# Two-layer delta-net and attention model with PEER expert lookup

A Trainium2 kernel in raw Bass, and a series of changes to it. Each change is traced through the code, then its result is given.

The kernel runs eight tile-layer pairs of 128 tokens: projections, short convolution, a gated delta rule, differential attention, then a PEER lookup. `PLAN` interleaves the expert work of the current and earlier pairs into named places of the current one. The pool queue gathers expert rows into the 15-slot `ring`; the vector engine dots the "U" rows, the scalar engine spreads coefficients into `wv`, and the tensor engine sums the "V" rows, four to a `rows_v` call, into `accs`. The sync queue streams weight pieces, and four PSUM work banks rotate between the tensor engine and the engines that empty them. Hand-counted semaphores such as `usedU`, `usedV`, `w_used`, `row_in`, `full` and `free` order all of it.

## The inputs

The reference program's inputs, by name, type and shape:

~~~text
x: float32 [1, 512, 1024]
rel_bias: float32 [32, 4]
attn_norm: float32 [2, 1024]
w_in: float32 [2, 1024, 3592]
gdn_conv: float32 [2, 4, 1536]
gdn_a_log: float32 [2, 4]
gdn_dt_bias: float32 [2, 4]
gdn_out_norm: float32 [2, 128]
sc_conv: float32 [2, 3, 256]
diff_q_norm: float32 [2, 32]
diff_k_norm: float32 [2, 32]
diff_lambda: float32 [2, 4, 32]
diff_subln: float32 [2, 64]
w_out: float32 [2, 1024, 1024]
ffn_norm: float32 [2, 1024]
peer_wq: float32 [2, 1024, 2048]
peer_keys: float32 [2, 8, 2, 128, 128]
peer_u: float32 [2, 16384, 1024]
peer_v: float32 [2, 16384, 1024]
~~~

## The kernel

This version passes the check below. Parts that the changes do not touch are left out, as marked.

~~~python
import math
from contextlib import ExitStack
import concourse.bass as bass
import numpy as np
from concourse import mybir
P = 128
D = 1024
SEQ = 512
DEPTH = 2
TILES = SEQ // P
PAIRS = DEPTH * TILES
KC = D // P
EPS = 1e-6
GH = 4
TAPS = 4
SC_TAPS = 3
IN_W = 3592
C_Z, C_B, C_A, C_SC, C_DQ, C_DV = 1536, 2048, 2052, 2056, 2824, 3336
BLK = IN_W // 8
BUCKETS = 32
MASK_ROW = BUCKETS
ROWS_OH = 64
MASKED = -1e30
GW = 1024
STRIP = 512
STRIP_IN = 640
EXPERTS = 16384
TOPK = 16
PH = 8
K = PH * TOPK
UNIT = 4
HALF = K // 2
NV = HALF // UNIT
SLOTS = 15
HELD = (('wq', 0, 0), ('wq', 0, 2), ('wq', 0, 4), ('wq', 0, 6), ('wq', 1, 0), ('wq', 1, 2), ('wq', 1, 4), ('wq', 1, 6))
LEVELS = 7
WSLOTS = 4
PG, PA, P_CW, P_SW, P_ON, P_QG, P_SUB, P_NA, P_DT, P_LAM = 0, 1024, 1032, 1080, 1086, 1214, 1278, 1342, 1346, 1350
P_W = 1351
MODE = ("solo", "follow") + ("lead", "follow") * 3
FRONT = {0: (0,), 2: (2, 3), 4: (4, 5), 6: (6, 7)}
BACK = {0: (1,)}
TAILS = {t: (t,) for t in range(PAIRS)}
def front_of(t):
    return FRONT.get(t, ())
def back_of(t):
    return BACK.get(t, ())
WIDE = 2
PIECES = 8
PIECE = KC // PIECES * WIDE * 512
def blocks_of(g):
    return range(WIDE * g, WIDE * g + WIDE)
def banks_of(kind, g, who):
    return [f"{kind}{b}.{k}" for k in who for b in blocks_of(g)]
def score_parts(t):
    return ((0,), (1,)) if t == 0 else ((0, 1),)
def order_of_banks(t):
    front, out = front_of(t), []
    out += [f"nT{i}.{k}" for k in front for i in range(2)]
    out += banks_of("pj", 0, front) + banks_of("pj", 1, front)
    out += [f"xT{i}.{t}" for i in range(3)]
    out += banks_of("pj", 2, front) + banks_of("pj", 3, front)
    out += [f"{n}.{t}" for n in
            ["sT0", "sT1", "gcum", "grow"]
            + ["cN0", "cN1", "cN2", "qhT", "khT", "kbT", "kk", "qk", "qgT", "X0"]
            + [f"{n}{m}" for m in range(1, LEVELS - 1) for n in ("X", "D", "DT")] + ["dT", "X6", "DT6"]
            + ["wT", "vn", "oo", "sn", "lg00", "lg01", "yT", "lg10", "lg11"]
            + [n for h in range(2) for n in (f"aT{h}", f"lg{h+2}0", f"lg{h+2}1", f"pv{h}")] + ["aT2", "pv2", "aT3", "pv3", "zT"]]
    tails = TAILS[t]
    out += banks_of("op", 0, tails)
    out += [f"mT{i}.{k}" for k in tails for i in range(2)]
    for part in score_parts(t):
        for g in part:
            out += banks_of("wq", g, tails)
        out += [f"{n}{i}.{k}" for k in tails for n in ("qT", "sc") for g in part for i in blocks_of(g)]
    out += [f"nT{i}.{k}" for k in back_of(t) for i in range(2)]
    out += [n for g in range(4) for n in banks_of("pj", g, back_of(t))]
    return out
# ... lines 79 to 84 left out
    if back_of(t):
        out += [("pj", g, back_of(t)) for g in range(4)]
    return out
BANKS = 4
WEIGHTS = [(t, kind, g, who) for t in range(PAIRS) for kind, g, who in weights_of(t)]
FIRST_ITEM = {(kind, g, k): PIECES * i for i, (t, kind, g, who) in enumerate(WEIGHTS) for k in who}
PRODUCT = {banks_of(kind, g, who)[-1]: PIECES * i + PIECES for i, (t, kind, g, who) in enumerate(WEIGHTS)}
HELD_AT = {}
for _i, (_t, _kind, _b, _who) in enumerate(WEIGHTS):
    for _p in range(PIECES):
        if (_kind, _b, _p) in HELD:
            HELD_AT[PIECES * _i + _p] = HELD.index((_kind, _b, _p))
EARLY = 5 * PIECES
def buffers():
    loads, arrives, last, count, turn = {}, {}, {}, {}, 0
    for i in range(PIECES * len(WEIGHTS)):
        layer, kept = WEIGHTS[i // PIECES][3][0] // TILES, False
        if i in HELD_AT:
            b = WSLOTS + HELD_AT[i]
            kept = last.get(b, -1) in HELD_AT and WEIGHTS[last[b] // PIECES][3][0] // TILES == layer
        elif i < EARLY:
            b = i % (WSLOTS + len(HELD))
        else:
            b, turn = turn % WSLOTS, turn + 1
        if not kept:
            loads[i], count[b] = (b, last.get(b)), count.get(b, 0) + 1
        arrives[i], last[b] = (b, 16 * count[b]), i
    return loads, arrives
LOADS, ARRIVES = buffers()
ALL_BANKS = [n for t in range(PAIRS) for n in order_of_banks(t)]
BANK = {n: (i % BANKS, i // BANKS + 1) for i, n in enumerate(ALL_BANKS)}
FULL = {}
_seen = [0] * BANKS
for _i, _n in enumerate(ALL_BANKS):
    _seen[_i % BANKS] += _n not in PRODUCT
    FULL[_n] = _seen[_i % BANKS]
TIMES = {"mx_ready": LEVELS, "eg_ready": 3, "gate_arg": 2, "g_ready": 2, "lg_ready": 8, "exp_ready": 8, "attn_ready": 4,
         "gates_arg": 2, "gates_exp": 2, "gelu_ready": 2, "gated": 2, "coef_ready": 2, "idx_ready": 2, "idxR_ready": 2}
def nth(name, k, i=1):
    return TIMES.get(name, 1) * k + i
SELECT = ""
PLAN = {
    0: 'sc:N r4:U r5:U r6:UU r7:U r8:UU r9:UUU r10:U r13:U r14:U r15:U r16:U r18:UU r19:U r20:U',
    1: 'n0:UUUUUUUUU n1:UUUU pj1:UU pj2:U pj3:UUUU xT:UUUUU pj4:R pj5:UUU pj6:UUUUUUU pj7:UU cN:UU kbT:UUUUUU X0:GCU L1:UU L2:UUV L3:UV L4:UVU L5:RUUU L6:UUUUU wT:UUUU vn:VUU sn:V y:UV at1:V at3:V pv3:UUUUU op1:UUUUUU wq0:UUUUUUUUUUUUUUUUU wq1:UU wq2:UUUU wq3:UUUU sc:UUGU r2:CV r3:V r4:V r5:V r6:VV r9:V r12:V r14:V r15:NVU r18:VV r19:V r20:VR',
    2: 'n0:UU n1:UUUUUUUUUUUUUU pj0:UUU pj1:UUVU pj2:UUUUUU pj3:UUUUVUUUUUUUUUUU xT:UUUUUUU pj5:UUUUUUUU pj6:UUUUU pj7:UUUUUU cN:UUVUV kbT:GVU X0:UV L1:UUV L2:UUUU L3:UV L4:UUV L5:UV L6:CUUUUS wT:UUV vn:UUUU sn:V y:VU at1:V at2:UV at3:V pv3:UUU op0:UUU op1:VUUURUUU nm:V wq0:UUUUUUUU wq1:UUUUUU wq2:UU wq3:UUU r2:N r3:V r4:VV r5:VVG r9:C r10:V r11:V r13:V r14:V r15:UUU r16:V r17:V r18:V r20:U turn:U',
    3: 'n0:UUVU pj3:UU xT:URV pj4:V pj6:U pj7:UU conv:VUU cN:UUV kbT:UUUUVUUUUU X0:UV L1:UVUUUUU L2:VUUUUUUU L3:U L4:UUUUUUUU L5:UUVUUUUU L6:UUUV wT:UVUUUUUUUU vn:SUGU sn:C y:UUUVV at1:V at2:UVVR at3:UUUU pv3:UUUVUU op0:UUU op1:UUUUUU wq0:UUUUUUU wq1:UU wq2:UUUUUUUU wq3:UUUUUUUUUUUUU sc:UUUUU r0:V r2:VVV r6:V r7:V r9:VVV r11:GV r13:C r15:V r17:V r19:VV r20:N turn:U',
    4: 'n0:UU n1:UUUUUUU pj0:UUUUUUUUUUUU pj1:UUUUUUUUUUU pj2:UUUUUUUUUUUUUUU pj3:UUU xT:UUU pj4:UUUUUUU pj5:UUUUUUUUU pj6:UUUUUUU pj7:GVUU conv:VU cN:VU kbT:VV X0:URV L1:UUU L2:V L3:V L4:V L5:VU L6:VUU wT:UCUUUVUUS vn:VUUUUU sn:UU y:UUVV at1:UV at2:V at3:UU pv3:U op0:UU op1:VV wq0:UUUUUUU wq1:U wq2:UU wq3:UUUU sc:URUUUU r1:V r3:NV r4:G r5:V r6:V r7:VVC r9:VV r12:VV r14:U r17:UUV r18:VUU r19:UUU r20:V r21:V turn:U',
    5: 'n0:V n1:U pj0:UUUUU pj2:UUUUU pj3:UUU xT:UV pj4:UUU pj5:U pj6:VUU pj7:U conv:RU cN:UUUVV kbT:VUUUU X0:UUUUV L1:UUU L2:VUUUU L3:UUVU L4:UUU L5:UU L6:UUUUVUV wT:GUUS vn:CUUUU sn:UV y:UUUUVUUV pv3:UUUUUUU op0:UUUUUUUUUUU op1:UUUVVU wq0:UUUUUUUUUUUUUUUUUU wq1:UUU wq2:UUUUU wq3:UUU sc:U r4:VV r6:V r9:VV r10:VV r12:GV r13:R r14:CV r16:V r17:V r18:VN r19:V r21:V turn:U',
    6: 'n0:V n1:UUUUUUUUUUU pj0:UUUUU pj1:RVU pj2:UUUUUUUU pj3:UUUUUU xT:UUUUUUUUU pj4:UUUU pj5:UUU pj6:UUUUUU pj7:UUUUUUUU cN:VUV kbT:V X0:VUV L1:GUU L2:UVUUU L3:UV L4:V L5:VUU L6:CUVU wT:VUUSU vn:UVUU sn:V y:UV at1:V at2:UV at3:U pv3:UUUUUUU op0:UUUU op1:UUUUUU wq0:UUU wq1:UUUUUUUUU wq2:UUUUU wq3:UUUUUUUUU sc:VU r2:VV r3:VV r5:R r6:V r9:GVV r10:V r12:V r13:N r14:U r15:C r16:VUVV r19:U turn:U',
    7: 'n0:UUU n1:VU pj1:U pj2:UV pj3:UUUUUUUU pj4:VU pj5:UUU pj6:UU pj7:VUUU conv:VUUUUU cN:UUV kbT:UUUVUU X0:R L1:UUUUUUUUV L2:VUUU L3:V L4:UUUV L5:UVVUUUUUU L6:UUU wT:UUUU vn:GUUUU sn:CV y:SUUUV at1:VVV at2:UVV at3:U pv3:UUUV op0:UUUU op1:UUUUUUVUU nm:UU wq0:UUUU wq1:UUUUUUUUU wq2:UUUUUUUUU wq3:UVU sc:UUV r0:V r1:UVUU r2:UVUV r4:VURU r5:G r6:VUUCV r8:VVN r9:VV r10:VUVUUUUU r11:UU r12:UUUUUURU r13:UUUUV r14:UUVUU r15:UUUUVU r16:UUVUUU r17:UUVUUUUUU r18:UU r19:VUUVUUUUUU r20:UUV r21:UUUUUUUUUUUU turn:UUUUUU',
    8: 'end:UUUUUUUGUVUCVUUSUVUUVUUUUUVURUVVUVVVUUVUVUUUUUVVUUUUVUUUUUUUUUUUUUUUVUUUUGUUUUCVVVVVVVVVVVSVVVVVV',
}
def schedule():
    out, row = {}, 0
    per_tile = {"U": K, "V": 2 * NV, "R": 2, "G": 2, "C": 2, "S": 1, "N": 1}
    n = dict.fromkeys(per_tile, 0)
    for t in range(PAIRS + 1):
        out[t] = []
        for part in PLAN[t].split():
            where, kinds = part.split(":")
            for kind in kinds:
                out[t].append((where, kind, n[kind] // per_tile[kind], n[kind] % per_tile[kind], row))
                n[kind] += 1
                row += {"U": 1, "V": UNIT}.get(kind, 0)
    assert all(n[k] == PAIRS * per_tile[k] for k in n), n
    return out
ORDER = schedule()
ROWS = [(kind, k, n) for t in ORDER for _, kind, k, n, _ in ORDER[t] for _ in range({"U": 1, "V": UNIT}.get(kind, 0))]
QUARTER = P // UNIT
WBUFS = 4
AHEAD = 2
def build(nc, x, rel_bias, attn_norm, w_in, gdn_conv, gdn_a_log, gdn_dt_bias, gdn_out_norm, sc_conv, diff_q_norm,
          diff_k_norm, diff_lambda, diff_subln, w_out, ffn_norm, peer_wq, peer_keys, peer_u, peer_v,
          bucket_onehot, out, strip_scr, keys_scr, par_scr, proj_scr):
    f32, i32, u32 = mybir.dt.float32, mybir.dt.int32, mybir.dt.uint32
    ALU = mybir.AluOpType
    ACT = mybir.ActivationFunctionType
    AX = mybir.AxisListType.X
    ctx = ExitStack()
    with ctx:
        def sb(name, cols, dt=f32):
            return ctx.enter_context(nc.sbuf_tensor(name, [P, cols], dt))
        def sem(name):
            return ctx.enter_context(nc.semaphore(name))
        hbuf = sb("hbuf", TILES * D)
        ring = sb("ring", SLOTS * D)
        held = sb("held", len(HELD) * PIECE)
# ... lines 172 to 193 left out
        work = [ctx.enter_context(nc.psum_tensor(f"work{b}", [P, 512], f32)) for b in range(BANKS)]
        accs = ctx.enter_context(nc.psum_tensor("accs", [P, D], f32))
        n2U = ctx.enter_context(nc.psum_tensor("n2U", [P, D], f32))
        acc = [accs[:, 512 * c:512 * c + 512] for c in range(2)]
        idle = acc + [n2U[:, 512 * c:512 * c + 512] for c in range(2)]
        S = {n: sem(n) for n in (
# ... lines 200 to 220 left out
        def v3(ap, b, c):
            return ap.rearrange("p (b c) -> p b c", b=b, c=c)
        def rep(ap, axis, n):
            s = list(ap.shape)
            return ap.unsqueeze(axis).to_broadcast(s[:axis] + [n] + s[axis:])
        def layer(j):
            return j // TILES
        def cut(ap, size, i):
            return ap[:, i * size:(i + 1) * size]
        conv_x, conv_y, sT, xs = ar[:, 0:1572], ar[:, 1572:3108], ar[:, 3108:3876], ar[:, 0:260]
# ... lines 231 to 239 left out
        def best_of(k):
            return raw(k)[:, 2816:2944]
        second = projB[:, 0:D]
        ssq, var, sd, rstd = small[:, 0:16], small[:, 16:32], small[:, 32:48], small[:, 48:64]
        beta, xa, g, ga1, ga2 = small[:, 64:68], small[:, 68:72], small[:, 72:76], small[:, 76:80], small[:, 80:84]
        gc, gl, eg, egl, ed, gdif = small[:, 84:88], small[:, 88:92], small[:, 92:96], small[:, 96:100], small[:, 100:104], small[:, 104:108]
        lmax, lneg, lsum, lrec = small[:, 108:116], small[:, 116:124], small[:, 124:132], small[:, 132:140]
        lcoef, gsum = small[:, 140:144], small[:, 146:154]
        grec = small[:, 154:162]
        hist, shist, iota16 = small[:, 162:198], small[:, 198:202], small[:, 202:218]
        w_in_d = w_in.rearrange("l (k p) n -> l p k n", p=P)
        w_out_d = w_out.rearrange("l (k p) n -> l p k n", p=P)
        wq_d = peer_wq.rearrange("l (k p) n -> l p k n", p=P)
        uT = peer_u.rearrange("l e d -> (l e) d")
        vT = peer_v.rearrange("l e d -> (l e) d")
        def wslot(i, n):
            deep, b = KC // PIECES, ARRIVES[i][0]
            buf = cut(wring, PIECE, b) if b < WSLOTS else cut(held, PIECE, b - WSLOTS)
            return buf[:, 0:deep * n].rearrange("p (k n) -> p k n", k=deep)
        def piece_in(i):
            b, count = ARRIVES[i]
            return (wrow + held_in)[b], count
        def steps(step):
            for t in range(PAIRS):
                step(t)
            step(PAIRS)
        def raw(k):
            return (proj, projB)[k % 2]
        def n2(k):
            return n2A
        def mixed(k, kc):
            return nT[:, kc * P:(kc + 1) * P]
        def normed(k, kc):
            return nT[:, kc * P:(kc + 1) * P]
        def par_of(l):
            return (par[:], par1)[l]
        def halves(ap, c):
            return ap[:, HALF * c:HALF * c + HALF].rearrange("p (j q) -> p q j", q=UNIT)
        def quarter(i):
            return slice(QUARTER * i, QUARTER * i + QUARTER)
        def columns(c, o):
            return slice(HALF * c + NV * o, HALF * c + NV * o + NV)
        def row_count(row):
            return 16 * (row // SLOTS + 1)
        def first_columns(k, c):
            return k == 0 and c == 0
        def keys_wide(k):
            return P * (k % TILES + 1)
        block = ctx.enter_context(nc.Block())
        @block.sync
        def _(sp):
            h3, x3 = hbuf[:].rearrange("p (t d) -> p t d", t=TILES), x[0].rearrange("(t p) d -> p t d", p=P)
            sp.dma_start(h3[:, 0:1], x3[:, 0:1]).then_inc(pro_load, 16)
            sp.dma_start(par[:, PA:PA + KC], attn_norm[0].rearrange("(k p) -> p k", p=P), allow_slow_non_contiguous=True).then_inc(pro_gain, 16)
            sp.dma_start(bucket_of[0:ROWS_OH], bucket_onehot).then_inc(pro_bias, 16)
            sp.dma_start(bias_of[0:BUCKETS], rel_bias).then_inc(pro_bias, 16)
            def tables():
                sp.wait_ge(pro_act, 8)
                for h in range(4):
                    sp.dma_start(strip_scr[h][:, 0:STRIP_IN], keys_out[:, h * GW:h * GW + STRIP_IN]).then_inc(pro_scr, 16)
                sp.wait_ge(pro_scr, 16 * 4)
                for h in range(4):
                    src = strip_scr[h].rearrange("p n -> (p n)")[127:127 + P * (GW - 1)].rearrange("(p n) -> p n", n=GW - 1)[:, 0:STRIP]
                    sp.dma_start(strip[:, h * STRIP:(h + 1) * STRIP], src).then_inc(pro_strip, 16)
                sp.wait_ge(pro_done, 1)
                sp.wait_ge(pro_ffn, 32)
                sp.dma_start(par_scr[1], par1).then_inc(pro_scr, 16)
                sp.wait_ge(pro_keyT, 8)
                for l in range(DEPTH):
                    sp.dma_start(keys_scr[l], keys_out[:, 2048 * l:2048 * l + 2048]).then_inc(pro_scr, 16)
            for i in range(PIECES * len(WEIGHTS)):
                t, kind, g, who = WEIGHTS[i // PIECES]
                k0 = KC // PIECES * (i % PIECES)
                if i == 4 * PIECES:
                    sp.dma_start(v3(keys_in, 32, P), peer_keys.rearrange("l h p n d -> n (l h p) d")).then_inc(pro_key, 16)
                    sp.dma_start(h3[:, 1:TILES], x3[:, 1:TILES]).then_inc(pro_rest, 16)
                if i == EARLY:
                    tables()
                if i not in LOADS:
                    continue
                b, last = LOADS[i]
                if last is not None:
                    sp.wait_ge(w_used, last + 1)
                src, n = {"pj": (w_in_d, WIDE * BLK), "op": (w_out_d, WIDE * 512), "wq": (wq_d, WIDE * 512)}[kind]
                sp.dma_start(wslot(i, n), src[layer(who[0]):layer(who[0]) + 1, :, k0:k0 + KC // PIECES, n * g:n * g + n].rearrange("o p k n -> p (o k) n")
                             ).then_inc((wrow + held_in)[b], 16)
            out_d = out[0].rearrange("(t p) d -> p t d", p=P)
            sp.wait_ge(out_ready, 1)
            sp.dma_start(out_d[:, 0:TILES - 1], h3[:, 0:TILES - 1]).then_inc(out_done, 16)
            sp.wait_ge(out_ready, 2)
            sp.dma_start(out_d[:, TILES - 1:TILES], h3[:, TILES - 1:TILES]).then_inc(out_done, 16)
            sp.wait_ge(out_done, 32)
        @block.gpsimd
        def _(pool):
            n = [0]
            def link(ins):
                n[0] += 1
                ins.then_inc(pro_pool, 1)
                pool.wait_ge(pro_pool, n[0])
# ... lines 339 to 351 left out
            for l in range(DEPTH):
                if l:
                    pool.dma_start(par_of(l)[:, PA:PA + KC], attn_norm[l].rearrange("(k p) -> p k", p=P), allow_slow_non_contiguous=True).then_inc(pro_misc, 16)
                for d, src in ((P_ON, gdn_out_norm[l]), (P_QG, diff_q_norm[l]), (P_QG + 32, diff_k_norm[l]), (P_SUB, diff_subln[l]),
                               (P_NA, gdn_a_log[l]), (P_DT, gdn_dt_bias[l])):
                    w = src.shape[0]
                    pool.dma_start(par_of(l)[:, d:d + w], src.partition_broadcast(P)).then_inc(pro_misc, 16)
                pool.dma_start(lam2[:, l * P:l * P + P], diff_lambda[l].rearrange("a b -> (a b)").partition_broadcast(P)).then_inc(pro_misc, 16)
                if l == 0:
                    pool.dma_start(taps[0:8], gdn_conv.rearrange("l t c -> (l t) c")).then_inc(pro_misc, 16)
                    pool.dma_start(sctaps[0:6], sc_conv.rearrange("l t c -> (l t) c")).then_inc(pro_misc, 16)
            pool.wait_ge(pro_done, 1)
            for l in range(DEPTH):
                pool.dma_start(par_of(l)[:, PG:PG + D], ffn_norm[l].partition_broadcast(P)).then_inc(pro_ffn, 16)
            seen = {"U": 0, "V": 0}
            def slot_free(row):
                if row < SLOTS:
                    return
                kind, k, n = ROWS[row - SLOTS]
                done = {"U": K, "V": 2 * NV}[kind] * k + n + 1
                if seen[kind] >= done:
                    return
                seen[kind] = done
                pool.wait_ge({"U": usedU, "V": usedV}[kind], done)
            def gather(table, idx, row):
                s = row % SLOTS
                nc.gpsimd.indirect_dma_start(ring[:, s * D:(s + 1) * D], None, table, bass.IndirectOffsetOnAxis(ap=idx, axis=0)).then_inc(row_in[s], 16)
            def step(t):
                for _, kind, k, n, row in ORDER[t]:
                    if kind == "U":
                        early = first_columns(k, n // HALF)
                        if early and n == 0:
                            pool.wait_ge(idx_first, 1)
                        if n % HALF == (HALF // 2 if early else 0):
                            pool.wait_ge(idx_ready, nth("idx_ready", k, n // HALF + 1))
                        slot_free(row)
                        gather(uT, idxU[k % 2][:, n:n + 1], row)
                    if kind == "V":
                        if n % NV == 0:
                            pool.wait_ge(idxR_ready, nth("idxR_ready", k, n // NV + 1))
                        for r in range(UNIT):
                            slot_free(row + r)
                            gather(vT, idxR[:, UNIT * n + r:UNIT * n + r + 1], row + r)
            steps(step)
        @block.scalar
        def _(act):
            def filled(name):
                b, o = BANK[name]
                if name in PRODUCT:
                    act.wait_ge(w_used, PRODUCT[name])
                else:
                    act.wait_ge(full[b], FULL[name])
                return work[b]
            def empty(name, dst, cols, scale=None, src=None):
                w = filled(name)
                s = w[:, 0:cols] if src is None else src(w)
                kw = {} if scale is None else {"scale": scale}
                nc.scalar.activation(dst, s, ACT.Copy, **kw).then_inc(free[BANK[name][0]], 1)
            def got(name, dst):
                empty(name, dst, 512)
            def got_normed(name, dst, i):
                w = filled(name)
                for k in range(4):
                    ins = nc.scalar.activation(dst[:, P * k:P * k + P], w[:, P * k:P * k + P], ACT.Copy, scale=par[:, PA + 4 * i + k:PA + 4 * i + k + 1])
                ins.then_inc(free[BANK[name][0]], 1)
            roots = [0]
            def root(n):
                roots[0] += 1
                act.wait_ge(S["var_ready"], roots[0])
                nc.scalar.activation(sd[:, 0:n], var[:, 0:n], ACT.Sqrt).then_inc(S["sd_ready"], 1)
            def coef_blocks(k, q):
                if 2 * NV * k + q >= WBUFS:
                    act.wait_ge(usedV, 2 * NV * k + q + 1 - WBUFS)
                if q % NV == 0:
                    act.wait_ge(S["coef_ready"], nth("coef_ready", k, q // NV + 1))
                for r in range(UNIT):
                    d, kk = UNIT * (q % WBUFS) + r, UNIT * q + r
                    ins = nc.scalar.activation(wv[:, d * QUARTER:(d + 1) * QUARTER], stack[:], ACT.Copy, scale=coefR[:, kk:kk + 1])
                ins.then_inc(blocks_ready, 1)
            def blocks_to(k, q):
                for i in range(q if q % NV == 0 else q + AHEAD, min(q + AHEAD, q // NV * NV + NV - 1) + 1):
                    coef_blocks(k, i)
            def first_norm(k, src, junk_at):
                nc.scalar.activation(junk_at, src, ACT.Square, accum_out=ssq[:, 0:1]).then_inc(S["ssq1_ready"], 1)
                root(1)
            def front(t, mix):
                lead = len(front_of(t)) > 1
                mix("n0")
                for k in front_of(t):
# ... lines 441 to 453 left out
                def proj_out(g):
                    for b in blocks_of(g):
                        mix(f"pj{b}")
                    for f in front_of(t):
                        for b in blocks_of(g):
                            empty(f"pj{b}.{f}", raw(f)[:, b * BLK:(b + 1) * BLK], BLK)
# ... lines 460 to 532 left out
            def stage_t(t, mix):
                tails = TAILS[t]
                mix("op0")
                mix("op1")
                act.wait_ge(w_used, PRODUCT[f"op1.{tails[-1]}"])
                if t == 0:
                    act.wait_ge(pro_scr, 16 * 7)
                act.dma_start(keysT, keys_scr[layer(t):layer(t) + 1].rearrange("o p n -> p (o n)")).then_inc(S["keys_loaded"], 16)
                mix("nm")
                for k in tails:
# ... lines 543 to 567 left out
                def second_out(g):
                    for f in back_of(t):
                        for b in blocks_of(g):
                            empty(f"pj{b}.{f}", raw(f)[:, b * BLK:(b + 1) * BLK], BLK)
# ... lines 572 to 584 left out
                        b = best_of(k)[:, HALF * c:HALF * c + HALF]
                        nc.scalar.activation(b, b, ACT.Exp).then_inc(S["gates_exp"], 1)
                        for i in range(8, 11):
                            mix(f"{r}{11 * c + i}")
                        second_out(2 * c + 1)
            def by_quarter(dst, src, c):
                for q in range(UNIT):
                    for o in range(UNIT):
                        ins = nc.scalar.activation(halves(dst, c)[quarter(o), q, :], src[quarter(q), columns(c, o)], ACT.Copy)
                return ins
            def row_numbers(k, c):
                if k:
                    act.wait_ge(usedV, 2 * NV * (k - 1) + NV * (c + 1))
                act.wait_ge(idx_ready, nth("idx_ready", k, c + 1))
                by_quarter(idxR[:], idxU[k % 2], c).then_inc(idxR_ready, 1)
            def coefs(k, c):
                act.wait_ge(S["gated"], nth("gated", k, c + 1))
                by_quarter(coefR[:], hid, c).then_inc(S["coef_ready"], 1)
            def gelu(k, c):
                act.wait_ge(usedU, K * k + HALF * (c + 1))
                h = hid[:, HALF * c:HALF * c + HALF]
                nc.scalar.activation(h, h, ACT.Gelu).then_inc(S["gelu_ready"], 1)
            def exps():
                act.wait_ge(pro_misc, 16 * 17)
                for l in range(DEPTH):
                    na = par_of(l)[:, P_NA:P_NA + 4]
                    nc.scalar.activation(na, na, ACT.Exp).then_inc(pro_exp, 1)
                act.wait_ge(pro_lam, 1)
                nc.scalar.activation(small[:, 0:4], small[:, 0:4], ACT.Exp).then_inc(pro_exp, 1)
            def strips_out():
                for i in range(8):
                    n = (512, STRIP_IN - 512)[i % 2]
                    act.wait_ge(pro_pe, i + 1)
                    nc.scalar.activation(keys_out[:, 512 * i:512 * i + n], idle[i % 4][:, 0:n], ACT.Copy).then_inc(pro_act, 1)
            def keys_back(i0):
                act.wait_ge(pro_strip, 64)
                for i in range(i0, i0 + 4):
                    act.wait_ge(pro_pe, 9 + i)
                    nc.scalar.activation(keys_out[:, 512 * i:512 * i + 512], idle[i % 4], ACT.Copy).then_inc(pro_keyT, 1)
            def prepare(name):
                if name == "pj2":
                    exps()
                if name == "conv":
                    strips_out()
                if name in ("at1", "at2"):
                    keys_back(4 * int(name[2]) - 4)
# ... lines 631 to 633 left out
            def step(t):
                def mix(name):
                    if t == 0:
                        prepare(name)
                    for where, kind, k, n, _ in ORDER[t]:
                        if where != name:
                            continue
                        if kind == "V":
                            blocks_to(k, n)
                        if kind == "G":
                            gelu(k, n)
                        if kind == "R":
                            row_numbers(k, n)
                        if kind == "C":
                            coefs(k, n)
                if t == PAIRS:
                    mix("end")
                    return
                front(t, mix)
                stage_a(t, mix)
                if TAILS[t]:
                    stage_t(t, mix)
            steps(step)
        @block.tensor
        def _(pe):
            def fill(name):
                b, o = BANK[name]
                if o > 1:
                    pe.wait_ge(free[b], o - 1)
                return work[b]
            def filled(name, ins):
                ins.then_inc(full[BANK[name][0]], 1)
            def out_of(name):
                b, o = BANK[name]
                pe.wait_ge(free[b], o)
            def flip(name, blocks, cols=P):
                w = fill(name)
                for i, s in enumerate(blocks):
                    ins = nc.tensor.transpose(w[:, i * P:(i + 1) * P], s, ident[:])
                filled(name, ins)
            def blocks(ap, n):
                return [ap[:, i * P:(i + 1) * P] for i in range(n)]
            def heads(name, pairs):
                w = fill(name)
                for i, (l, r) in enumerate(pairs):
                    ins = nc.tensor.matmul(w[:, i * P:(i + 1) * P], l, r, start=True, stop=True)
                filled(name, ins)
            def rows_v(k, q, row):
                if q == 0 and k:
                    pe.wait_ge(S["acc_read"], nth("acc_read", k - 1))
                pe.wait_ge(blocks_ready, 2 * NV * k + q + 1)
                for r in range(UNIT):
                    pe.wait_ge(row_in[(row + r) % SLOTS], row_count(row + r))
                for c in range(2):
                    for r in range(UNIT):
                        d, s = UNIT * (q % WBUFS) + r, (row + r) % SLOTS
                        ins = nc.tensor.matmul(acc[c][quarter(r), :], wv[:, d * QUARTER:(d + 1) * QUARTER], ring[:, s * D + 512 * c:s * D + 512 * c + 512],
                                               start=(q == 0), stop=(q == 2 * NV - 1))
                ins.then_inc(usedV, 1)
            def product(kind, g, who, left, n):
                names = banks_of(kind, g, who)
                deep = KC // PIECES
                for piece in range(PIECES):
                    i = FIRST_ITEM[kind, g, who[0]] + piece
                    pe.wait_ge(*piece_in(i))
                    for kc in range(deep * piece, deep * piece + deep):
                        for k in who:
                            for b in blocks_of(g):
                                name = f"{kind}{b}.{k}"
                                w = fill(name) if kc == 0 else work[BANK[name][0]]
                                ins = nc.tensor.matmul(w[:, 0:n], left(k, kc), wslot(i, WIDE * n)[:, kc % deep, n * (b % WIDE):n * (b % WIDE) + n],
                                                       start=(kc == 0), stop=(kc == KC - 1))
                                if kc == KC - 1 and name != names[-1]:
                                    filled(name, ins)
                    ins.then_inc(w_used, 1)
            def first_left(k, kc):
                return (nTk if k % 2 else nT[:])[:, kc * P:(kc + 1) * P]
# ... lines 711 to 806 left out
                def logits(h):
                    for m in range(2):
                        name = f"lg{h}{m}.{k}"
                        w = fill(name)
                        b, o = h // 2, 32 * (2 * (h % 2) + m)
                        filled(name, nc.tensor.matmul(w[:, 0:wide], qTa[o:o + 32, b * P:(b + 1) * P], keyT[o:o + 32, b * SEQ:b * SEQ + wide], start=True, stop=True))
                def turned(h):
                    pe.wait_ge(S["attn_ready"], nth("attn_ready", k, h + 1))
                    o = (h % 2) * 1024
                    flip(f"aT{h}.{k}", blocks(lgs[:, o:o + wide], wide // P))
                def values(h):
                    out_of(f"aT{h}.{k}")
                    w = fill(f"pv{h}.{k}")
                    for kt in range(wide // P):
                        ins = nc.tensor.matmul(w[:, 0:64], aTs[:, 512 * (h % 2) + kt * P:512 * (h % 2) + (kt + 1) * P],
                                               vcache[:, kt * 256 + 64 * h:kt * 256 + 64 * h + 64], start=(kt == 0), stop=(kt == wide // P - 1))
                    filled(f"pv{h}.{k}", ins)
# ... lines 824 to 881 left out
            def tap_columns():
                pe.wait_ge(pro_misc, 16 * 17)
                for b in range(12):
                    nc.tensor.transpose(accs[:, b * 8:(b + 1) * 8], taps[0:8, b * P:(b + 1) * P], ident[0:8, 0:8])
                for b in range(2):
                    ins = nc.tensor.transpose(accs[:, 128 + b * 8:134 + b * 8], sctaps[0:6, b * P:(b + 1) * P], ident[0:6, 0:6])
                ins.then_inc(pro_taps, 1)
# ... lines 889 to 899 left out
            def key_columns(i0):
                pe.wait_ge(pro_key, 16)
                for i in range(i0, i0 + 4):
                    pe.wait_ge(pro_act, min(8, i + 5))
                    if i >= 4:
                        pe.wait_ge(pro_keyT, i - 3)
# ... lines 906 to 909 left out
            def prepare(name):
                if name == "pj2":
                    tap_columns()
                if name == "conv":
                    bias_strips()
                if name in ("at1", "at2"):
                    key_columns(4 * int(name[2]) - 4)
# ... lines 917 to 920 left out
            def step(t):
                def mix(name):
                    if t == 0:
                        prepare(name)
                    for where, kind, k, n, row in ORDER[t]:
                        if where == name and kind == "V":
                            rows_v(k, n, row)
                if t == PAIRS:
                    mix("end")
                    return
                stage_a(t, mix)
                if TAILS[t]:
                    stage_t(t, mix)
            steps(step)
        @block.vector
        def _(dve):
            count = {}
            V = nc.vector
            def link(ins, signal="dve_chain"):
                if isinstance(signal, str):
                    count[signal] = count.get(signal, 0) + 1
                    signal = (S[signal], count[signal])
                ins.then_inc(signal[0], 1)
                dve.wait_ge(*signal)
            def filled(name):
                b, o = BANK[name]
                if name in PRODUCT:
                    dve.wait_ge(w_used, PRODUCT[name])
                else:
                    dve.wait_ge(full[b], FULL[name])
                return work[b], (free[b], o)
            def emptied(name):
                b, o = BANK[name]
                dve.wait_ge(free[b], o)
            roots = [0]
            def root(n, width):
                V.tensor_scalar(var[:, 0:n], ssq[:, 0:n], 1.0 / width, EPS, ALU.mult, ALU.add).then_inc(S["var_ready"], 1)
                roots[0] += 1
                dve.wait_ge(S["sd_ready"], roots[0])
                link(V.reciprocal(rstd[:, 0:n], sd[:, 0:n]))
            def squares(tmp, ap, n, w):
                link(V.tensor_tensor(tmp, ap, ap, ALU.mult))
                link(V.tensor_reduce(ssq[:, 0:n], v3(tmp, n, w), AX, ALU.add))
            def dot(k, kk, row):
                if k and kk % HALF == 0:
                    dve.wait_ge(S["coef_ready"], nth("coef_ready", k - 1, kk // HALF + 1))
                s = row % SLOTS
                dve.wait_ge(row_in[s], row_count(row))
                rw = ring[:, s * D:(s + 1) * D]
                V.tensor_tensor_reduce(out=rw, in0=rw, in1=n2U[:], scale=1.0, scalar=0.0, op0=ALU.mult, op1=ALU.add,
                                       accum_out=hid[:, kk:kk + 1]).then_inc(usedU, 1)
# ... lines 972 to 989 left out
            def first_norm(k, at, dst):
                dve.wait_ge(S["ssq1_ready"], nth("ssq1_ready", k))
                root(1, D)
                V.tensor_scalar(dst, at, rstd[:, 0:1], None, ALU.mult).then_inc(S["normed1"], 1)
            def stage_a(t, mix):
                k, X = t, raw(t)
# ... lines 996 to 1015 left out
                def tap(t):
                    link(V.tensor_tensor(t3, x3[:, :, t:t + P], rep(cw[:, :, t], 2, P), ALU.mult))
                    link(V.tensor_tensor(y3, y3, t3, ALU.add), "conv_done" if t == TAPS - 1 else "dve_chain")
# ... lines 1019 to 1083 left out
                def level(m):
                    link(V.scalar_tensor_tensor(out=v3((mxa, mxb)[m % 2], 4, P), in0=rep(depth[:], 1, 4), scalar=m + 1.0, in1=v3(lt, 4, P),
                                                op0=ALU.is_equal, op1=ALU.mult), "mx_ready")
# ... lines 1087 to 1188 left out
            def select(t, k, c, mix):
# ... lines 1190 to 1199 left out
                def of_half(ap, n):
                    return ap[:, n * c:n * c + n]
                def pick(h0, heads, mix, signal, last):
                    n = TOPK * heads
                    def part(ap, per_head):
                        return ap[:, per_head * h0:per_head * (h0 + heads)]
# ... lines 1206 to 1228 left out
                    if k >= 2:
                        dve.wait_ge(idxR_ready, nth("idxR_ready", k - 2, c + 1))
                    V.tensor_scalar(part(idxU[k % 2][:], TOPK), ea, float(EXPERTS * layer(k)), None, ALU.add).then_inc(signal, 1)
                b3 = v3(of_half(best_of(k), HALF), PH // 2, TOPK)
                gs, gr = of_half(gsum, PH // 2), of_half(grec, PH // 2)
                if first_columns(k, c):
                    pick(0, PH // 4, lambda name: None, idx_first, False)
                    pick(PH // 4, PH // 4, mix, idx_ready, True)
                else:
                    pick(PH // 2 * c, PH // 2, mix, idx_ready, True)
                dve.wait_ge(S["gates_exp"], nth("gates_exp", k, c + 1))
                link(V.tensor_reduce(gs, b3, AX, ALU.add))
                link(V.reciprocal(gr, gs))
                link(V.tensor_tensor(v3(of_half(gateU[k % 2][:], HALF), PH // 2, TOPK), b3, rep(gr, 2, TOPK), ALU.mult))
                mix(f"{r}{o + 10}")
            def sums_in(k):
                dve.wait_ge(usedV, 2 * NV * (k + 1))
                hh = cut(hbuf, D, k % TILES)
                link(V.tensor_tensor(hh, hh, accs[:], ALU.add), "acc_read")
            def gated_by(k, c):
                dve.wait_ge(S["gelu_ready"], nth("gelu_ready", k, c + 1))
                h = slice(HALF * c, HALF * c + HALF)
                link(V.tensor_tensor(hid[:, h], hid[:, h], gateU[k % 2][:, h], ALU.mult), "gated")
            def meet():
                dve.drain().then_inc(dve_drained, 1)
                dve.wait_ge(dve_drained, 1)
                dve.wait_ge(act_end, 1)
                dve.wait_ge(pe_end, 1)
                dve.sem_inc(met, 1)
                dve.sem_inc(step_go, 1)
            def step(t):
                def mix(name):
                    if t == 0 and name == "n1":
                        prepare()
                    for where, kind, k, n, row in ORDER[t]:
                        if where != name:
                            continue
                        if kind == "U":
                            dot(k, n, row)
                        if kind == "S":
                            sums_in(k)
                        if kind == "C":
                            gated_by(k, n)
                        if kind == "N":
                            if k:
                                dve.wait_ge(usedU, K * k)
                            link(V.tensor_copy(n2U[:], n2(k)[:]))
                        if kind == "S" and t == PAIRS:
                            dve.sem_inc(out_ready, 1)
                if t == PAIRS:
                    mix("end")
                    return
                stage_a(t, mix)
                if TAILS[t]:
                    stage_t(t, mix)
                mix("turn")
            n = [0]
            def plink(ins):
                n[0] += 1
                ins.then_inc(pro_chain, 1)
                dve.wait_ge(pro_chain, n[0])
# ... lines 1290 to 1333 left out
_INS = ["x", "rel_bias", "attn_norm", "w_in", "gdn_conv", "gdn_a_log", "gdn_dt_bias", "gdn_out_norm", "sc_conv", "diff_q_norm",
# ... lines 1335 to 1346 left out
def kernel(**inputs):
# ... lines 1348 to 1353 left out
    for name in _INS + ["bucket_onehot"]:
        a = _np.ascontiguousarray(inputs[name] if name in inputs else _bucket_onehot())
        arrays[f"in_{name}"] = a
        args.append(nc.dram_tensor(f"in_{name}", a.shape, _mybir.dt.from_np(a.dtype), kind="ExternalInput").ap())
    args.append(nc.dram_tensor("out_0", (1, SEQ, D), _mybir.dt.float32, kind="ExternalOutput").ap())
    args.append(nc.dram_tensor("strip_scr", (4, P, GW), _mybir.dt.float32).ap())
    args.append(nc.dram_tensor("keys_scr", (DEPTH, P, 2048), _mybir.dt.float32).ap())
    args.append(nc.dram_tensor("par_scr", (DEPTH, P, P_W), _mybir.dt.float32).ap())
    args.append(nc.dram_tensor("proj_scr", (P, IN_W), _mybir.dt.float32).ap())
# ... lines 1363 to 1366 left out
~~~

## The check

Each version is built for the chip and then run in the instruction-level simulator with its race detector on. The run must end, and the outputs must be finite and agree with the reference within bounds. A version can fail by a data race (a PSUM bank conflict among them), a semaphore race, a deadlock, NaN or inf, wrong values, a read of memory that it has not written, or a refusal by the build. The simulator fills memory that was never written with NaN and refuses most reads of bytes that still belong to an earlier tile.

## Change 1, to the kernel above

~~~diff
--- before.py
+++ after.py
@@ -683,13 +683,12 @@
                     pe.wait_ge(S["acc_read"], nth("acc_read", k - 1))
                 pe.wait_ge(blocks_ready, 2 * NV * k + q + 1)
                 for r in range(UNIT):
-                    pe.wait_ge(row_in[(row + r) % SLOTS], row_count(row + r))
-                for c in range(2):
-                    for r in range(UNIT):
-                        d, s = UNIT * (q % WBUFS) + r, (row + r) % SLOTS
+                    d, s = UNIT * (q % WBUFS) + r, (row + r) % SLOTS
+                    pe.wait_ge(row_in[s], row_count(row + r))
+                    for c in range(2):
                         ins = nc.tensor.matmul(acc[c][quarter(r), :], wv[:, d * QUARTER:(d + 1) * QUARTER], ring[:, s * D + 512 * c:s * D + 512 * c + 512],
                                                start=(q == 0), stop=(q == 2 * NV - 1))
-                ins.then_inc(usedV, 1)
+                    ins.then_inc(usedV, 1)
             def product(kind, g, who, left, n):
                 names = banks_of(kind, g, who)
                 deep = KC // PIECES
~~~

The change reorders the loops in `rows_v` so that each row's `row_in` wait comes just before its two matmuls, and `usedV` rises once per row instead of once per call. Two things are to be checked: whether each `usedV` threshold in `slot_free`, `coef_blocks`, `row_numbers` and `sums_in` implies the reads or sums it stands for, and whether the reordered matmuls accumulate correctly in `accs`.

`rows_v` now raises `usedV` four times per call, yet `ROWS` still stores the call index for all four rows and `slot_free` still computes `{"U": K, "V": 2 * NV}[kind] * k + n + 1`. `PLAN` gives tile 0's first call, at `L2`, rows 69 to 72. Row 84 reuses row 69's slot: it waits for `usedV` of 1 and sets `seen["V"]` to 1. Row 85 reuses slot 10 from row 70, whose entry also yields 1, so `slot_free` returns at once. The value 1 now comes from row 69's second matmul; row 70's matmuls follow it, so the gather can overwrite slot 10 in `ring` before they read it.

`coef_blocks`, `row_numbers` and `sums_in` are short too; 32 in `sums_in` is reached after 8 of 32 calls. The pool comes first: row 85 follows that first increment unheld, while block 4 of `wv` waits only at `L4`.

In `accs`, each `acc[c][quarter(r), :]` is one 512-column bank in one 32-partition quadrant, started once at `q == 0`. The Trainium skill's PSUM page limits the clearing to that bank and quadrant, so the loop order is harmless. The `ring` race remains.

Verdict: it fails with a data race.

Result: the version failed with a data race.

~~~text
RaceCondition: Single-core race (core 0)
WRITE(ring) without proper synchronization with prior op READ(ring) which is PE instruction #551, but this WRITE is only synchronized with PE instructions through #550. The current op is SDMA packets on SWDGE queue 0 (qPoolDynamic) engines 0,1,2,3,4,5,6,7,8,9,10,11,12,13,14,15 (#104 on engine 0).
Prior Instruction I-12379 :  PE Matmult wait:S[row10]>=80 out=[dt.float32@accs_set+32768:[[1024, 32], [1, 512]]] in=[dt.float32@ring_set+10240:[[15360, 128], [1, 512]], dt.float32@wv_set+32:[[512, 128], [1, 32]]] start_tensor_calc=True stop_tensor_calc=False tile_size=(128, 32) tile_position=(0, 32) 
[cut]
~~~

## Change 2, to the kernel above

~~~diff
--- before.py
+++ after.py
@@ -94,23 +94,8 @@
     for _p in range(PIECES):
         if (_kind, _b, _p) in HELD:
             HELD_AT[PIECES * _i + _p] = HELD.index((_kind, _b, _p))
-EARLY = 5 * PIECES
-def buffers():
-    loads, arrives, last, count, turn = {}, {}, {}, {}, 0
-    for i in range(PIECES * len(WEIGHTS)):
-        layer, kept = WEIGHTS[i // PIECES][3][0] // TILES, False
-        if i in HELD_AT:
-            b = WSLOTS + HELD_AT[i]
-            kept = last.get(b, -1) in HELD_AT and WEIGHTS[last[b] // PIECES][3][0] // TILES == layer
-        elif i < EARLY:
-            b = i % (WSLOTS + len(HELD))
-        else:
-            b, turn = turn % WSLOTS, turn + 1
-        if not kept:
-            loads[i], count[b] = (b, last.get(b)), count.get(b, 0) + 1
-        arrives[i], last[b] = (b, 16 * count[b]), i
-    return loads, arrives
-LOADS, ARRIVES = buffers()
+STREAM = [i for i in range(PIECES * len(WEIGHTS)) if i not in HELD_AT]
+PLACE = {i: n for n, i in enumerate(STREAM)}
 ALL_BANKS = [n for t in range(PAIRS) for n in order_of_banks(t)]
 BANK = {n: (i % BANKS, i // BANKS + 1) for i, n in enumerate(ALL_BANKS)}
 FULL = {}
@@ -149,7 +134,7 @@
     assert all(n[k] == PAIRS * per_tile[k] for k in n), n
     return out
 ORDER = schedule()
-ROWS = [(kind, k, n) for t in ORDER for _, kind, k, n, _ in ORDER[t] for _ in range({"U": 1, "V": UNIT}.get(kind, 0))]
+ROWS = [(kind, k, UNIT * n + r if kind == "V" else n) for t in ORDER for _, kind, k, n, _ in ORDER[t] for r in range({"U": 1, "V": UNIT}.get(kind, 0))]
 QUARTER = P // UNIT
 WBUFS = 4
 AHEAD = 2
@@ -253,12 +238,19 @@
         uT = peer_u.rearrange("l e d -> (l e) d")
         vT = peer_v.rearrange("l e d -> (l e) d")
         def wslot(i, n):
-            deep, b = KC // PIECES, ARRIVES[i][0]
-            buf = cut(wring, PIECE, b) if b < WSLOTS else cut(held, PIECE, b - WSLOTS)
-            return buf[:, 0:deep * n].rearrange("p (k n) -> p k n", k=deep)
+            deep = KC // PIECES
+            if i in HELD_AT:
+                return cut(held, PIECE, HELD_AT[i])[:, 0:deep * n].rearrange("p (k n) -> p k n", k=deep)
+            s = (PLACE[i] % WSLOTS) * PIECE
+            return wring[:, s:s + deep * n].rearrange("p (k n) -> p k n", k=deep)
         def piece_in(i):
-            b, count = ARRIVES[i]
-            return (wrow + held_in)[b], count
+            if i in HELD_AT:
+                return held_in[HELD_AT[i]], 16 * (1 + layer(WEIGHTS[i // PIECES][3][0]))
+            return wrow[PLACE[i] % WSLOTS], 16 * (PLACE[i] // WSLOTS + 1)
+        def first_of_layer(i):
+            same = [j for j in HELD_AT if HELD_AT[j] == HELD_AT[i]]
+            l = layer(WEIGHTS[i // PIECES][3][0])
+            return i == min(j for j in same if layer(WEIGHTS[j // PIECES][3][0]) == l), max([j for j in same if layer(WEIGHTS[j // PIECES][3][0]) < l], default=None)
         def steps(step):
             for t in range(PAIRS):
                 step(t)
@@ -313,16 +305,22 @@
                 if i == 4 * PIECES:
                     sp.dma_start(v3(keys_in, 32, P), peer_keys.rearrange("l h p n d -> n (l h p) d")).then_inc(pro_key, 16)
                     sp.dma_start(h3[:, 1:TILES], x3[:, 1:TILES]).then_inc(pro_rest, 16)
-                if i == EARLY:
+                if i == 4 * PIECES + 4:
                     tables()
-                if i not in LOADS:
-                    continue
-                b, last = LOADS[i]
-                if last is not None:
-                    sp.wait_ge(w_used, last + 1)
+                if i in HELD_AT:
+                    first, last = first_of_layer(i)
+                    if not first:
+                        continue
+                    if last is not None:
+                        sp.wait_ge(w_used, last + 1)
+                    into = held_in[HELD_AT[i]]
+                else:
+                    if PLACE[i] >= WSLOTS:
+                        sp.wait_ge(w_used, STREAM[PLACE[i] - WSLOTS] + 1)
+                    into = wrow[PLACE[i] % WSLOTS]
                 src, n = {"pj": (w_in_d, WIDE * BLK), "op": (w_out_d, WIDE * 512), "wq": (wq_d, WIDE * 512)}[kind]
                 sp.dma_start(wslot(i, n), src[layer(who[0]):layer(who[0]) + 1, :, k0:k0 + KC // PIECES, n * g:n * g + n].rearrange("o p k n -> p (o k) n")
-                             ).then_inc((wrow + held_in)[b], 16)
+                             ).then_inc(into, 16)
             out_d = out[0].rearrange("(t p) d -> p t d", p=P)
             sp.wait_ge(out_ready, 1)
             sp.dma_start(out_d[:, 0:TILES - 1], h3[:, 0:TILES - 1]).then_inc(out_done, 16)
@@ -368,7 +366,7 @@
                 if row < SLOTS:
                     return
                 kind, k, n = ROWS[row - SLOTS]
-                done = {"U": K, "V": 2 * NV}[kind] * k + n + 1
+                done = K * k + n + 1
                 if seen[kind] >= done:
                     return
                 seen[kind] = done
@@ -683,13 +681,12 @@
                     pe.wait_ge(S["acc_read"], nth("acc_read", k - 1))
                 pe.wait_ge(blocks_ready, 2 * NV * k + q + 1)
                 for r in range(UNIT):
-                    pe.wait_ge(row_in[(row + r) % SLOTS], row_count(row + r))
-                for c in range(2):
-                    for r in range(UNIT):
-                        d, s = UNIT * (q % WBUFS) + r, (row + r) % SLOTS
+                    d, s = UNIT * (q % WBUFS) + r, (row + r) % SLOTS
+                    pe.wait_ge(row_in[s], row_count(row + r))
+                    for c in range(2):
                         ins = nc.tensor.matmul(acc[c][quarter(r), :], wv[:, d * QUARTER:(d + 1) * QUARTER], ring[:, s * D + 512 * c:s * D + 512 * c + 512],
                                                start=(q == 0), stop=(q == 2 * NV - 1))
-                ins.then_inc(usedV, 1)
+                    ins.then_inc(usedV, 1)
             def product(kind, g, who, left, n):
                 names = banks_of(kind, g, who)
                 deep = KC // PIECES
@@ -1242,7 +1239,7 @@
                 link(V.tensor_tensor(v3(of_half(gateU[k % 2][:], HALF), PH // 2, TOPK), b3, rep(gr, 2, TOPK), ALU.mult))
                 mix(f"{r}{o + 10}")
             def sums_in(k):
-                dve.wait_ge(usedV, 2 * NV * (k + 1))
+                dve.wait_ge(usedV, UNIT * 2 * NV * (k + 1))
                 hh = cut(hbuf, D, k % TILES)
                 link(V.tensor_tensor(hh, hh, accs[:], ALU.add), "acc_read")
             def gated_by(k, c):
~~~

The change gives streamed and held weight pieces separate buffers, calls `tables` earlier, and counts `usedV` per row, with new thresholds in `slot_free` and `sums_in`. Two things are to be checked: whether every load into `wring` or `held` waits for the last read of the piece it replaces, and whether the `usedV` waits in `coef_blocks` and `row_numbers` cover all reads of `wv` and `idxR`.

`PLACE` sends streamed piece number p to buffer `p % WSLOTS` of `wring`, and its load waits for `w_used` of `STREAM[PLACE[i] - WSLOTS] + 1`. `product` raises `w_used` on the last matmul of every piece, held ones included, in item order, and the Trainium skill's TensorE page states that matmuls complete in program order. A held piece is loaded once per layer, and layer 1's load waits for the last layer 0 item plus one. Both buffers are protected.

`usedV` now counts rows, four per unit, but `coef_blocks` still waits for `2 * NV * k + q + 1 - WBUFS`. In `PLAN[1]` unit 8 stands at `r2:CV` and unit 10 at `r4:V`, where `blocks_to` builds block 12. Block 12 reuses the four `wv` columns groups of unit 8, since 12 and 8 agree modulo `WBUFS`. Its wait is for 9, reached at the first row of unit 2; unit 8 finishes at 36. The activation may overwrite `wv` while unit 8's matmuls still have to read it.

`row_numbers` has the same shortfall, 16 rows for 16 units, but its first such wait comes later, at `r20`.

Verdict: it fails with a data race.

Result: the version failed with a data race.

~~~text
RaceCondition: Single-core race (core 0)
WRITE(wv) without proper synchronization with prior op READ(wv) which is PE instruction #812, but this WRITE is only synchronized with PE instructions through #810.
Prior Instruction I-13563 :  PE Matmult out=[dt.float32@accs_set+512:[[1024, 32], [1, 512]]] in=[dt.float32@ring_set+10752:[[15360, 128], [1, 512]], dt.float32@wv_set:[[512, 128], [1, 32]]] start_tensor_calc=False stop_tensor_calc=False tile_size=(128, 32) tile_position=(0, 0)  update:S[usedV]++1
Current Instruction I-9455 : ACT Activation wait:S[usedV]>=9 out=[dt.float32@wv_set:[[512, 128], [1, 32]]] in=[dt.float32@stack_set:[[32, 128], [1, 32]], 0, dt.float32@coefR_set+48:[[128, 128], [1, 1]], 0] func=ActivationFunctionType.Copy 
~~~

## Change 3, to the kernel above

This one passes the check and is taken as given; a later change starts from it.

~~~diff
--- before.py
+++ after.py
@@ -94,23 +94,8 @@
     for _p in range(PIECES):
         if (_kind, _b, _p) in HELD:
             HELD_AT[PIECES * _i + _p] = HELD.index((_kind, _b, _p))
-EARLY = 5 * PIECES
-def buffers():
-    loads, arrives, last, count, turn = {}, {}, {}, {}, 0
-    for i in range(PIECES * len(WEIGHTS)):
-        layer, kept = WEIGHTS[i // PIECES][3][0] // TILES, False
-        if i in HELD_AT:
-            b = WSLOTS + HELD_AT[i]
-            kept = last.get(b, -1) in HELD_AT and WEIGHTS[last[b] // PIECES][3][0] // TILES == layer
-        elif i < EARLY:
-            b = i % (WSLOTS + len(HELD))
-        else:
-            b, turn = turn % WSLOTS, turn + 1
-        if not kept:
-            loads[i], count[b] = (b, last.get(b)), count.get(b, 0) + 1
-        arrives[i], last[b] = (b, 16 * count[b]), i
-    return loads, arrives
-LOADS, ARRIVES = buffers()
+STREAM = [i for i in range(PIECES * len(WEIGHTS)) if i not in HELD_AT]
+PLACE = {i: n for n, i in enumerate(STREAM)}
 ALL_BANKS = [n for t in range(PAIRS) for n in order_of_banks(t)]
 BANK = {n: (i % BANKS, i // BANKS + 1) for i, n in enumerate(ALL_BANKS)}
 FULL = {}
@@ -149,7 +134,7 @@
     assert all(n[k] == PAIRS * per_tile[k] for k in n), n
     return out
 ORDER = schedule()
-ROWS = [(kind, k, n) for t in ORDER for _, kind, k, n, _ in ORDER[t] for _ in range({"U": 1, "V": UNIT}.get(kind, 0))]
+ROWS = [(kind, k, UNIT * n + r if kind == "V" else n) for t in ORDER for _, kind, k, n, _ in ORDER[t] for r in range({"U": 1, "V": UNIT}.get(kind, 0))]
 QUARTER = P // UNIT
 WBUFS = 4
 AHEAD = 2
@@ -253,12 +238,19 @@
         uT = peer_u.rearrange("l e d -> (l e) d")
         vT = peer_v.rearrange("l e d -> (l e) d")
         def wslot(i, n):
-            deep, b = KC // PIECES, ARRIVES[i][0]
-            buf = cut(wring, PIECE, b) if b < WSLOTS else cut(held, PIECE, b - WSLOTS)
-            return buf[:, 0:deep * n].rearrange("p (k n) -> p k n", k=deep)
+            deep = KC // PIECES
+            if i in HELD_AT:
+                return cut(held, PIECE, HELD_AT[i])[:, 0:deep * n].rearrange("p (k n) -> p k n", k=deep)
+            s = (PLACE[i] % WSLOTS) * PIECE
+            return wring[:, s:s + deep * n].rearrange("p (k n) -> p k n", k=deep)
         def piece_in(i):
-            b, count = ARRIVES[i]
-            return (wrow + held_in)[b], count
+            if i in HELD_AT:
+                return held_in[HELD_AT[i]], 16 * (1 + layer(WEIGHTS[i // PIECES][3][0]))
+            return wrow[PLACE[i] % WSLOTS], 16 * (PLACE[i] // WSLOTS + 1)
+        def first_of_layer(i):
+            same = [j for j in HELD_AT if HELD_AT[j] == HELD_AT[i]]
+            l = layer(WEIGHTS[i // PIECES][3][0])
+            return i == min(j for j in same if layer(WEIGHTS[j // PIECES][3][0]) == l), max([j for j in same if layer(WEIGHTS[j // PIECES][3][0]) < l], default=None)
         def steps(step):
             for t in range(PAIRS):
                 step(t)
@@ -313,16 +305,22 @@
                 if i == 4 * PIECES:
                     sp.dma_start(v3(keys_in, 32, P), peer_keys.rearrange("l h p n d -> n (l h p) d")).then_inc(pro_key, 16)
                     sp.dma_start(h3[:, 1:TILES], x3[:, 1:TILES]).then_inc(pro_rest, 16)
-                if i == EARLY:
+                if i == 4 * PIECES + 4:
                     tables()
-                if i not in LOADS:
-                    continue
-                b, last = LOADS[i]
-                if last is not None:
-                    sp.wait_ge(w_used, last + 1)
+                if i in HELD_AT:
+                    first, last = first_of_layer(i)
+                    if not first:
+                        continue
+                    if last is not None:
+                        sp.wait_ge(w_used, last + 1)
+                    into = held_in[HELD_AT[i]]
+                else:
+                    if PLACE[i] >= WSLOTS:
+                        sp.wait_ge(w_used, STREAM[PLACE[i] - WSLOTS] + 1)
+                    into = wrow[PLACE[i] % WSLOTS]
                 src, n = {"pj": (w_in_d, WIDE * BLK), "op": (w_out_d, WIDE * 512), "wq": (wq_d, WIDE * 512)}[kind]
                 sp.dma_start(wslot(i, n), src[layer(who[0]):layer(who[0]) + 1, :, k0:k0 + KC // PIECES, n * g:n * g + n].rearrange("o p k n -> p (o k) n")
-                             ).then_inc((wrow + held_in)[b], 16)
+                             ).then_inc(into, 16)
             out_d = out[0].rearrange("(t p) d -> p t d", p=P)
             sp.wait_ge(out_ready, 1)
             sp.dma_start(out_d[:, 0:TILES - 1], h3[:, 0:TILES - 1]).then_inc(out_done, 16)
@@ -368,7 +366,7 @@
                 if row < SLOTS:
                     return
                 kind, k, n = ROWS[row - SLOTS]
-                done = {"U": K, "V": 2 * NV}[kind] * k + n + 1
+                done = K * k + n + 1
                 if seen[kind] >= done:
                     return
                 seen[kind] = done
@@ -421,7 +419,7 @@
                 nc.scalar.activation(sd[:, 0:n], var[:, 0:n], ACT.Sqrt).then_inc(S["sd_ready"], 1)
             def coef_blocks(k, q):
                 if 2 * NV * k + q >= WBUFS:
-                    act.wait_ge(usedV, 2 * NV * k + q + 1 - WBUFS)
+                    act.wait_ge(usedV, UNIT * (2 * NV * k + q + 1 - WBUFS))
                 if q % NV == 0:
                     act.wait_ge(S["coef_ready"], nth("coef_ready", k, q // NV + 1))
                 for r in range(UNIT):
@@ -683,13 +681,12 @@
                     pe.wait_ge(S["acc_read"], nth("acc_read", k - 1))
                 pe.wait_ge(blocks_ready, 2 * NV * k + q + 1)
                 for r in range(UNIT):
-                    pe.wait_ge(row_in[(row + r) % SLOTS], row_count(row + r))
-                for c in range(2):
-                    for r in range(UNIT):
-                        d, s = UNIT * (q % WBUFS) + r, (row + r) % SLOTS
+                    d, s = UNIT * (q % WBUFS) + r, (row + r) % SLOTS
+                    pe.wait_ge(row_in[s], row_count(row + r))
+                    for c in range(2):
                         ins = nc.tensor.matmul(acc[c][quarter(r), :], wv[:, d * QUARTER:(d + 1) * QUARTER], ring[:, s * D + 512 * c:s * D + 512 * c + 512],
                                                start=(q == 0), stop=(q == 2 * NV - 1))
-                ins.then_inc(usedV, 1)
+                    ins.then_inc(usedV, 1)
             def product(kind, g, who, left, n):
                 names = banks_of(kind, g, who)
                 deep = KC // PIECES
@@ -1242,7 +1239,7 @@
                 link(V.tensor_tensor(v3(of_half(gateU[k % 2][:], HALF), PH // 2, TOPK), b3, rep(gr, 2, TOPK), ALU.mult))
                 mix(f"{r}{o + 10}")
             def sums_in(k):
-                dve.wait_ge(usedV, 2 * NV * (k + 1))
+                dve.wait_ge(usedV, UNIT * 2 * NV * (k + 1))
                 hh = cut(hbuf, D, k % TILES)
                 link(V.tensor_tensor(hh, hh, accs[:], ALU.add), "acc_read")
             def gated_by(k, c):
~~~

## Change 4, on top of change 3

~~~diff
--- before.py
+++ after.py
@@ -592,7 +592,7 @@
                 return ins
             def row_numbers(k, c):
                 if k:
-                    act.wait_ge(usedV, 2 * NV * (k - 1) + NV * (c + 1))
+                    act.wait_ge(usedV, UNIT * (2 * NV * (k - 1) + NV * (c + 1)))
                 act.wait_ge(idx_ready, nth("idx_ready", k, c + 1))
                 by_quarter(idxR[:], idxU[k % 2], c).then_inc(idxR_ready, 1)
             def coefs(k, c):
~~~

The change multiplies the `usedV` threshold in `row_numbers` by `UNIT`. Two things are to be checked: whether the new threshold is reached by `rows_v` calls that need nothing the scalar engine issues after this wait, and whether it, with the waits in `slot_free`, `coef_blocks` and `sums_in`, counts rows and so protects `idxR`, `ring`, `wv` and `accs`.

For `k` of 1 and `c` of 0 the wait becomes `UNIT * 16`, or 64 rows. It stands at `r20:VR`, after 22 units; unit 21 made the scalar engine build block 23, and `coef_blocks` there already waited for `UNIT * (23 + 1 - 4)`, or 80. At `pj1:RVU` in `PLAN[6]`, after 148 units, the threshold is 576, while block 149 has already waited for 584. No R with `k` above 0 stands fewer than two units into the following half, and the second unit's block waits for just the threshold. The wait is therefore met on arrival and depends on nothing later in that stream.

`usedV` rises once per row, 128 times per tile. Half `c` of `idxR` serves 64 rows, and the threshold counts all of them, each gathered before its matmuls. `ROWS` stores `UNIT * n + r`, so `K * k + n + 1` in `slot_free` is the exact row that read the `ring` slot. `coef_blocks` waits for all four rows of unit `q - 4` before rewriting its `wv` blocks, and `sums_in` for `128 * (k + 1)`. All four buffers are counted in one unit.

Verdict: it passes the check.

Result: the version passed the check.

## Change 5, on top of change 4

~~~diff
--- before.py
+++ after.py
@@ -366,7 +366,7 @@
                 if row < SLOTS:
                     return
                 kind, k, n = ROWS[row - SLOTS]
-                done = K * k + n + 1
+                done = {"U": K, "V": 2 * NV}[kind] * k + n + 1
                 if seen[kind] >= done:
                     return
                 seen[kind] = done
~~~

The change makes `slot_free` compute its threshold with `2 * NV` rows of kind "V" per tile in place of `K`, while `ROWS` and `usedV` stay as they were. Two things are to be checked: whether the value waited for on `usedV` implies that the matmuls have read the `ring` slot being refilled, and whether `seen` skips a wait only when an earlier one covers it.

`usedV` rises once per row, 128 times per tile, and `ROWS` stores the row index `UNIT * n + r`, from 0 to 127. With `2 * NV` the threshold is `32 * k + n + 1`. For tile 0 this equals the row count, but for tile 1 row 0 it is 33, where the reading matmuls bring `usedV` to 129.

`PLAN` places tile 1's unit 0 at `wT:UUV` in `PLAN[2]`, after 219 "U" rows and 32 units, so its first row is row 347, in slot 2. Unit 2 at `y:VU` takes rows 359 to 362, and row 362 reuses slot 2. By then row 355 has asked about row 340, the last row of tile 0, and set `seen["V"]` to 128. For row 362 the computed 33 is below 128, so `slot_free` returns without any wait.

The skip is valid for the number 33, but the number does not stand for the read. The earlier wait covers tile 0 alone, so the gather for row 362 may overwrite slot 2 of `ring` before unit 0 of tile 1 has read row 347.

Verdict: it fails with a data race.

Result: the version failed with a data race.

~~~text
RaceCondition: Single-core race (core 0)
WRITE(ring) without proper synchronization with prior op READ(ring) which is PE instruction #1287, but this WRITE is only synchronized with PE instructions through #1282. The current op is SDMA packets on SWDGE queue 0 (qPoolDynamic) engines 0,1,2,3,4,5,6,7,8,9,10,11,12,13,14,15 (#381 on engine 0).
Prior Instruction I-13634 :  PE Matmult wait:S[row2]>=384 out=[dt.float32@accs_set:[[1024, 32], [1, 512]]] in=[dt.float32@ring_set+2048:[[15360, 128], [1, 512]], dt.float32@wv_set:[[512, 128], [1, 32]]] start_tensor_calc=True stop_tensor_calc=False tile_size=(128, 32) tile_position=(0, 0) 
[cut]
~~~
